# A change to a kernel

A Trainium2 kernel in raw Bass. Each change is traced through the code before it is run; then its result is given, and at the end why.

## The inputs

From the reference program:

~~~python
D_MODEL = 1024
BATCH = 1
SEQ = 256
DEPTH = 2
N_MIXERS = 3
BLOCK = 128
NORM_EPS = 1e-6
SB_HEADS = 16
SB_HEAD_DIM = 64
SB_WIDTH = SB_HEADS * SB_HEAD_DIM
MLA_HEADS = 8
MLA_NOPE_DIM = 128
MLA_ROPE_DIM = 64
MLA_QK_DIM = MLA_NOPE_DIM + MLA_ROPE_DIM
MLA_V_DIM = 128
MLA_Q_RANK = 256
MLA_KV_RANK = 128
MLA_WIDTH = MLA_HEADS * MLA_V_DIM
ROPE_THETA = 10000.0
SWA_HEADS = 16
SWA_KV_HEADS = 4
SWA_GROUP = SWA_HEADS // SWA_KV_HEADS
SWA_HEAD_DIM = 64
SWA_WINDOW = 128
SWA_WIDTH = SWA_HEADS * SWA_HEAD_DIM
DEPTH_2 = 1
GRID_W = 64
CTX_LEN = 256
N_MOD = 6
EPS = 1e-6
NEG_INF = -1e30
D_MIX = D_MODEL
NA_HEAD_DIM = 64
D_NA = D_MIX // 2
NA_HEADS = D_NA // NA_HEAD_DIM
NA_WIN_H = 8
NA_WIN_W = 16
RPB_H = 2 * NA_WIN_H - 1
RPB_W = 2 * NA_WIN_W - 1
D_HY = D_MIX // 4
HY_ORDER = 2
HY_SHORT = 3
HY_EMB = 33
HY_FILT = 64
HY_FAST_DECAY = 0.3
HY_SLOW_DECAY = 1.5
HY_TARGET = 1e-2
D_CF = D_MIX - D_NA - D_HY
CF_KERNEL = 31
D_IN = 3 * D_NA + (HY_ORDER + 1) * D_HY + 2 * D_CF
def setup_inputs(seed=0):
    out = dict(first_inputs(seed))
    for name, value in second_inputs(seed + 1).items():
        if name != "x":
            out[name + "_2"] = value
    return out
def setup_inputs(seed=0):
    import zlib
    import numpy as np
    out = dict(_drawn_inputs(seed))
    spreads = {}
    factors = {'l0_norm': 4.179,
     'l1_norm': 8.0,
     'l1_q_a_norm': 8.0,
     'l1_kv_a_norm': 8.0,
     'l1_q_head_norm': 8.0,
     'l1_k_head_norm': 8.0,
     'ctx_2': 2.844,
     'b_mod_2': 4.706,
     'norm1_g_2': 8.0,
     'norm2_g_2': 28.059,
     'na_rpb_2': 64.0,
     'hy_short_b_2': 21.529,
     'hy_filt_b1_2': 8.0,
     'hy_filt_freq_2': 8.0,
     'hy_filt_b2_2': 8.0,
     'cf_dw_b_2': 64.0,
     'cf_ln_g_2': 200.0,
     'cf_ln_b_2': 200.0,
     'final_norm_g_2': 25.26,
     'cf_dw_w_2': 3.109}
    for name, (base, spread) in spreads.items():
        noise = np.random.default_rng([zlib.crc32(name.encode()), seed]).standard_normal(out[name].shape)
        drawn = base * np.exp(spread * noise) if base else spread * noise
        out[name] = jnp.asarray(drawn.astype(out[name].dtype))
    for name, factor in factors.items():
        out[name] = (out[name] * factor).astype(out[name].dtype)
    return out
~~~

## The kernel

This version passes the check below. Parts that the changes do not touch are left out, as marked.

~~~python
# ... lines 1 to 4 stand in the diff
from concourse import mybir
F32 = mybir.dt.float32
ALU = mybir.AluOpType
ACT = mybir.ActivationFunctionType
AX = mybir.AxisListType
T = 256
D = 1024
NEG = -1e30
NSLOT = 6
SLOT = 4096
TWO_PI = 2.0 * math.pi
MAGIC = 1.5 * 2.0 ** 23
COLS = {}
def _cols_layout():
    at = 0
    for name, n in [("l0_norm", 8), ("l1_norm", 8), ("q_a", 2), ("kv_a", 1), ("gq", 1), ("gk", 1),
                    ("b_mod", 48), ("norm1", 8), ("norm2", 8), ("final", 8), ("c", 16),
                    ("sw", 18), ("sb", 6), ("bd", 4), ("cw", 62), ("cb", 2), ("lng", 2), ("lnb", 2)]:
        COLS[name] = (at, n)
        at += n
    return at
NCOL = _cols_layout()
# ... lines 27 to 43 stand in the diff
    def tensor_scalar(self, *a, **k):
        return lambda e: e.tensor_scalar(*a, **k)
    def tensor_tensor(self, *a, **k):
        return lambda e: e.tensor_tensor(*a, **k)
    def scalar_tensor_tensor(self, *a, **k):
        return lambda e: e.scalar_tensor_tensor(*a, **k)
    def tensor_copy(self, *a, **k):
        return lambda e: e.tensor_copy(*a, **k)
# ... lines 52 to 59 left out
    def max(self, *a, **k):
        return lambda e: e.max(*a, **k)
# ... lines 62 to 70 left out
class Queue:
    def __init__(self, name, sem):
        self.name, self.sem, self.n, self.items, self.seen = name, sem, 0, [], {}
# ... lines 74 to 84 left out
    def __call__(self, fn, *after):
        self.waits(after)
        self.n += 1
        self.items.append(("i", fn(REC), self.sem, 1))
        return (self.sem, self.n)
    def dma(self, fn, sem, *after):
        self.waits(after)
        self.items.append(("i", fn(REC), sem, 16))
    def more(self, fn):
        self.items.append(("m", fn(REC)))
class Buf:
    def __init__(self, ap):
        self.ap, self.free = ap, ()
# ... lines 98 to 100 left out
def _program(nc, I, O, ctx, level):
    def sb(name, n, p=128):
        return ctx.enter_context(nc.sbuf_tensor(name, [p, n], F32))
    def sem(name):
        return ctx.enter_context(nc.semaphore(name))
    pe = Queue("pe", sem("s_pe"))
    act = Queue("act", sem("s_act"))
    dve = Queue("dve", sem("s_dve"))
    pool = Queue("pool", sem("s_pool"))
# ... lines 110 to 127 stand in the diff
    sm = sb("sm", 256)
    rowg = sb("rowg", 128)
    rw = sb("rw", 128)
    fp = sb("fp", 3, 64)
    banks = [Buf(ctx.enter_context(nc.psum_tensor(f"ps{i}", [128, 512], F32))) for i in range(8)]
# ... lines 133 to 138 left out
    def c_(name, a=None, b=None):
        at, n = CONST[name]
        return CC[:, at + (a or 0):at + (n if b is None else b)]
    def p_(name, i=0, n=1):
        at, _ = COLS[name]
        return PC[:, at + i:at + i + n]
    def v3(t, c, w=T, at=0):
        return t[:, at:at + c * w].rearrange("p (c t) -> p c t", c=c)
    s_ld = {}
    def load(q, name, dst, src, *after):
        s = sem("s_ld_" + name)
# ... lines 150 to 167 stand in the diff
        return dst, (slot_sem[i], 16 * slot_uses[i]), i
    def done_with(i, *toks):
        slot_free[i] = toks
    def wview(w, a, n):
# ... lines 172 to 189 stand in the diff
        ko = []
        for c in range(nch):
            k3 = dve(lambda e, c=c: e.scalar_tensor_tensor(out(c), src(c), scale_of(c), sm_r, ALU.mult, ALU.mult),
                     k2, k_pc)
            if bias_of is not None:
# ... lines 195 to 200 stand in the diff
    def proj_T(W, kW, hsrc, kh, cols, nch, consume):
        for j0 in range(0, len(cols), 2):
            b = bank()
            js = cols[j0:j0 + 2]
            for n, j in enumerate(js):
                for c in range(nch):
                    first = n == 0 and c == 0
                    if c < nch - 1:
                        pe.waits([kW, kh[c]] + (list(b.free) if first else []))
                        pe.more(lambda e, n=n, j=j, c=c: mm(
                            e, b.ap[:, n * T:(n + 1) * T], W[:, c, j:j + 128], hsrc(c), c == 0, False))
                    else:
                        k = pe(lambda e, n=n, j=j, c=c: mm(
                            e, b.ap[:, n * T:(n + 1) * T], W[:, c, j:j + 128], hsrc(c), c == 0, True), kW, kh[c],
                            *(b.free if first else ()))
            b.free = consume(j0, b, k)
        return k
    def proj_tok(W, kW, hsrc, kh, t, a, n, nch, consume, order=None):
        b = bank()
        for c in range(nch):
            f = lambda e, c=c: mm(e, b.ap[:, 0:n], hsrc(c)[:, t * 128:(t + 1) * 128], W[:, c, a:a + n], c == 0, c == nch - 1)
            if c < nch - 1:
                pe.waits([kW, kh[c]] + (list(b.free) if c == 0 else []))
# ... lines 224 to 226 left out
        b.free = consume(b, k)
        return k
    fillers = []
    def fill(n=1):
        for _ in range(n):
            if fillers:
                fillers.pop(0)()
    def gate_T(W, kW, h_, kh, cols, nch, dst, ch0, k_free=()):
        ks = []
        def consume(j0, b, k):
            o = v3(dst, 8)[:, ch0 + j0:ch0 + j0 + 2, :]
            bb = b.ap[:, :].rearrange("p (c t) -> p c t", c=2)
            k1 = act(lambda e: e.activation(o, bb, ACT.Tanh, scale=0.5), k, *k_free)
            k2 = dve(lambda e: e.scalar_tensor_tensor(o, o, 1.0, bb, ALU.add, ALU.mult), k1)
            ks.append(k2)
# ... lines 242 to 250 stand in the diff
                    c = half * 4 + j0 + n
                    xc = xT[:, c * T:(c + 1) * T]
                    if scale_of is None:
                        kk = dve(lambda e, n=n, xc=xc: e.tensor_tensor(xc, b.ap[:, n * T:(n + 1) * T], xc, ALU.add), k, *k_extra)
                    else:
                        kk = dve(lambda e, n=n, xc=xc, c=c: e.scalar_tensor_tensor(
                            xc, b.ap[:, n * T:(n + 1) * T], scale_of(c), xc, ALU.mult, ALU.add), k, *k_extra)
                    kx[c] = kk
                return (kk,)
            k = proj_T(W, kW, u, ku, [0, 128, 256, 384], 8, consume)
# ... lines 261 to 271 stand in the diff
    cview = PC[:, COLS["c"][0]:COLS["c"][0] + 16].rearrange("p (c t) -> p c t", c=8)
    k_c0 = dve(lambda e: e.memset(sil[:, :], 0.0))
    k_c = act(lambda e: e.activation(s2, cview, ACT.Tanh, scale=0.5), k_pc, k_c0)
# ... lines 275 to 277 left out
    mtmp = Buf(BB[:, 0:512])
    def mod_piece(g, i):
        b = banks[5]
        def run():
            W, kW, slot = piece(I["w_mod_2"][0].rearrange("(c p) n -> p c n", p=128)[:, 2 * i:2 * i + 2, g * 2048:(g + 1) * 2048], 2, 2048)
            pe.waits([k_c, kW, *b.free])
# ... lines 284 to 292 left out
            if i == 3:
# ... lines 294 to 297 left out
                src = b.ap[:, :].rearrange("p (j q r) -> p q j r", j=4, q=4)[:, :, :, 0:2]
# ... lines 299 to 308 left out
    def m_(group, c, ctx_=0):
        j = (group * 8 + c) * 2 + ctx_
        return mod[:, j:j + 1]
    def hyena_filters():
# ... lines 313 to 323 left out
        kk = BB[0:64, 1280:1536]
# ... lines 325 to 350 left out
        ks = []
# ... lines 352 to 370 left out
        for dst, rhs, lhs in [(KA[:, 0, :], summ, lambda t: fw[:, t, 0:128]), (KA[:, 1, :], summ, lambda t: fw[:, t, 128:256]),
# ... lines 372 to 379 left out
            last.append(k)
            yield
        kz0 = pool(lambda e: e.memset(KB[0:1, 0, :], 0.0), last[2])
        k_spec.extend([kz0, *last])
    def kb0(t):
        return v3(CC, 2, 512, at=CONST["fwd"][0])[:, t, 256:384]
# ... lines 386 to 407 stand in the diff
    for half in range(2):
        W, kW, i = piece(wview(w, 2048 + half * 512, 512), 8, 512)
        for t in range(2):
            def consume(b, k, t=t, half=half):
                k2 = dve(lambda e: e.tensor_copy(V[:, t * 1024 + half * 512:t * 1024 + half * 512 + 512], b.ap[:, :]), k)
                kv[(t, half)] = k2
                return (k2,)
            k = proj_tok(W, kW, hc, kh, t, 0, 512, 8, consume)
        done_with(i, k)
    kg = []
    for half in range(2):
        W, kW, i = piece(wview(w, 3072 + half * 512, 512), 8, 512)
        k, ks = gate_T(W, kW, hc, kh, [0, 128, 256, 384], 8, G, half * 4)
        kg += ks
        done_with(i, k)
    for _ in hy_steps:
        pass
    act.items.append(("t", "natural_log_exp_and_others"))
    k_hdone = (pe.sem, pe.n)
    def sb_attention():
# ... lines 428 to 455 left out
                    k6 = pool(lambda e, a=a: e.tensor_tensor(L.ap[:, a:a + 128], L.ap[:, a:a + 128], c_("m01"), ALU.mult), k4, k_cc)
# ... lines 457 to 470 left out
        ku = []
        def stage_o(h0):
# ... lines 473 to 485 left out
            k3 = dve(lambda e: e.scalar_tensor_tensor(U[:, c * T:(c + 1) * T], b.ap[:, 0:256], 0.5,
                                                      G[:, c * T:(c + 1) * T], ALU.mult, ALU.mult), k, kg[c // 2], *k_spec)
            b.free = (k3,)
            ku.append(k3)
# ... lines 490 to 496 stand in the diff
            if 0 <= i - 2 < 8:
                stage_o(2 * i - 4)
        return ku
# ... lines 500 to 510 stand in the diff
    W, kW, i = piece(wview(w, 0, 448), 8, 448)
    lat = [S[:, 0:448], S[:, 448:896]]
    klat = []
    for t in range(2):
        def consume(b, k, t=t):
            k2 = act(lambda e: e.activation(lat[t], b.ap[:, 0:448], ACT.Copy), k, kh[-1])
            klat.append(k2)
# ... lines 518 to 529 stand in the diff
    latT = v3(R, 3, T)
    klt = []
    k_prev = None
    stat_k = []
    for t in range(2):
        k = act(lambda e, t=t: e.activation(sq[:, 0:256], lat[t][:, 0:256], ACT.Square, accum_out=sm[:, 32 + 4 * t:33 + 4 * t]), klat[t])
        k = act(lambda e, t=t: e.activation(sq[:, 256:384], lat[t][:, 256:384], ACT.Square, accum_out=sm[:, 33 + 4 * t:34 + 4 * t]), k)
        k = act(lambda e, t=t: e.activation(sq[:, 384:448], lat[t][:, 384:448], ACT.Square, accum_out=sm[:, 34 + 4 * t:35 + 4 * t]), k)
        ka = dve(lambda e, t=t: e.tensor_scalar(sm[:, 40 + 4 * t:41 + 4 * t], sm[:, 32 + 4 * t:33 + 4 * t], 1.0 / 256, 1e-6, ALU.mult, ALU.add), k)
        kb = dve(lambda e, t=t: e.tensor_scalar(sm[:, 41 + 4 * t:42 + 4 * t], sm[:, 33 + 4 * t:34 + 4 * t], 1.0 / 128, 1e-6, ALU.mult, ALU.add), k)
        k2 = rsq(sm[:, 40 + 4 * t:42 + 4 * t], ka, kb)
# ... lines 541 to 546 stand in the diff
            b, o = (bq, j * T) if j < 2 else (bk, 0)
            k = pe(lambda e, t=t, j=j, b=b, o=o: e.transpose(b.ap[:, o + t * 128:o + t * 128 + 128], lat[t][:, j * 128:(j + 1) * 128], c_("ident")),
                   *stat_k[t], *(b.free if t == 0 else ()))
    klq = []
    for j in range(3):
        b, o = (bq, j * T) if j < 2 else (bk, 0)
# ... lines 553 to 562 stand in the diff
    qt = [S[:, 0:1536], U[:, 0:1536]]
    kt = [SCK[0], SCK[1]] if False else None
    ssq = sm[:, 64:96]
    kss = {}
    pe_rope = R[:, 3 * T:3 * T + 128]
    t1 = R[:, 4 * T:4 * T + 64]
    cosd = lambda t: c_("cosd", 64 * t, 64 * t + 64)
    sind = lambda t: c_("sind", 64 * t, 64 * t + 64)
    kpe = []
    for t in range(2):
# ... lines 573 to 575 left out
        ka = dve(lambda e, t=t, x_=x_, o=o: e.tensor_tensor(o, x_, cosd(t), ALU.mult), k)
        kb = dve(lambda e, t=t, x_=x_: e.tensor_tensor(t1[:, 0:32], x_[:, 32:64], sind(t)[:, 0:32], ALU.mult), k, *kpe[-1:])
        kc = dve(lambda e, t=t, x_=x_: e.tensor_tensor(t1[:, 32:64], x_[:, 0:32], sind(t)[:, 32:64], ALU.mult), k)
        kpe.append(dve(lambda e, o=o: e.tensor_tensor(o, o, t1, ALU.add), ka, kb, kc))
    qn = {}
    sqb = [Buf(R[:, 5 * T:5 * T + 512]), Buf(R[:, 7 * T:7 * T + 512])]
# ... lines 582 to 584 left out
    for t in range(2):
        for g in range(4):
            def consume(b, k, t=t, g=g):
                o = qt[t][:, g * 384:(g + 1) * 384]
                s = sqb[nsq[0] % 2]
                nsq[0] += 1
                k1 = act(lambda e: e.activation(o, b.ap[:, 0:384], ACT.Copy), k, kpe[0], kpe[1], klq[2])
                k2 = act(lambda e: e.activation(s.ap[:, 0:384], b.ap[:, 0:384], ACT.Square), k, *s.free)
                k3 = dve(lambda e: e.tensor_reduce(ssq[:, t * 8 + 2 * g:t * 8 + 2 * g + 2],
                                                   s.ap[:, 0:384].rearrange("p (h d) -> p h d", h=2), AX.X, ALU.add), k2)
                s.free = (k3,)
                k_qt[(t, g)] = (k1, k3)
                return (k1, k2)
# ... lines 598 to 601 left out
    for t in range(2):
# ... lines 603 to 610 left out
        ka = dve(lambda e, tm2=tm2, tmp=tmp, sb_=sb_: e.tensor_tensor(tm2[:, :, 0:32], tmp[:, :, 32:64], sb_(0, 32), ALU.mult), k, *kqr[-1:])
        kb = dve(lambda e, tm2=tm2, tmp=tmp, sb_=sb_: e.tensor_tensor(tm2[:, :, 32:64], tmp[:, :, 0:32], sb_(32, 64), ALU.mult), k)
        kc = dve(lambda e, tmp=tmp, cb_=cb_: e.tensor_tensor(tmp, tmp, cb_, ALU.mult), ka, kb)
        kqr.append(dve(lambda e, qv=qv, tmp=tmp, tm2=tm2: e.tensor_tensor(qv, tmp, tm2, ALU.add), kc, ka, kb))
    for s in sqb:
        s.free = (kqr[-1],)
    scq = sm[:, 96:112]
# ... lines 618 to 624 stand in the diff
        b = bank()
        for n in range(4):
            h, t = 2 * hp + n // 2, n % 2
            k = pe(lambda e, n=n, h=h, t=t, b=b: e.transpose(b.ap[:, n * 128:(n + 1) * 128], qt[t][:, h * 192:h * 192 + 128], c_("ident")),
                   k_qt[(t, h // 2)][0], *(b.free if n == 0 else ()))
        k = act(lambda e, hp=hp, b=b: e.activation(A[:, 2 * hp * T:(2 * hp + 2) * T], b.ap[:, :], ACT.Copy, scale=p_("gq")), k)
        b.free = (k,)
        k_qnT[hp] = k
    qr2 = R[:, 5 * T:5 * T + 512]
    for t in range(2):
# ... lines 635 to 639 left out
        kk = dve(lambda e, b=b, t=t: e.tensor_copy(qrT[:, :, t * 128:(t + 1) * 128], b.ap[:, :].rearrange("p (c t) -> p c t", c=4)), k, (pe.sem, pe.n))
        b.free = (kk,)
        k_qrT[(t, 0)] = kk
        k_qrT[(0, 1)] = k
    k_r2 = k
    ktk = [S[:, 0:1024], U[:, 0:1024]]
    ssk = sm[:, 80:96]
    k_kt = {}
    kvv = {}
    trans_done = (pe.sem, pe.n)
    for t in range(2):
        for g in range(4):
            def consume(b, k, t=t, g=g):
                bb = b.ap[:, :].rearrange("p (h d) -> p h d", h=2)
                o = ktk[t][:, g * 256:(g + 1) * 256].rearrange("p (h d) -> p h d", h=2)
                vv = V[:, t * 1024 + g * 256:t * 1024 + (g + 1) * 256].rearrange("p (h d) -> p h d", h=2)
                s = sqb[nsq[0] % 2]
                nsq[0] += 1
                k1 = act(lambda e: e.activation(o, bb[:, :, 0:128], ACT.Copy), k, trans_done, *kqr)
                k2 = act(lambda e: e.activation(s.ap[:, 0:256].rearrange("p (h d) -> p h d", h=2), bb[:, :, 0:128], ACT.Square), k, *s.free, k_r2)
                k3 = dve(lambda e: e.tensor_reduce(ssk[:, t * 8 + 2 * g:t * 8 + 2 * g + 2],
                                                   s.ap[:, 0:256].rearrange("p (h d) -> p h d", h=2), AX.X, ALU.add), k2)
                k4 = dve(lambda e: e.tensor_copy(vv, bb[:, :, 128:256]), k)
                s.free = (k3,)
                k_kt[(t, g)] = (k1, k3)
                kvv[(t, g)] = k4
# ... lines 666 to 694 stand in the diff
        b = bank()
        for n in range(4):
            h, t = 2 * hp + n // 2, n % 2
            k = pe(lambda e, n=n, h=h, t=t, b=b: e.transpose(b.ap[:, n * 128:(n + 1) * 128], ktk[t][:, h * 128:h * 128 + 128], c_("ident")),
                   knorm[t], *(b.free if n == 0 else ()))
        k = act(lambda e, hp=hp, b=b: e.activation(A[:, (8 + 2 * hp) * T:(8 + 2 * hp + 2) * T], b.ap[:, :], ACT.Copy, scale=p_("gk")), k)
        b.free = (k,)
        k_knT[hp] = k
    k_alltr = (pe.sem, pe.n)
    def mla_attention():
# ... lines 705 to 709 left out
        ku = []
# ... lines 711 to 753 left out
        def stage_o(h):
# ... lines 755 to 757 left out
            pe.more(lambda e: mm(e, b.ap[:, 0:256], V[:, h * 128:(h + 1) * 128], q.ap[:, 0:256], True, True, True))
            k = pe(lambda e: mm(e, b.ap[:, 128:256], V[:, 1024 + h * 128:1024 + (h + 1) * 128], q.ap[:, 256:384], False, True, True))
            q.free = (k,)
            k3 = dve(lambda e: e.scalar_tensor_tensor(U[:, h * T:(h + 1) * T], b.ap[:, 0:256], 0.5, G[:, h * T:(h + 1) * T], ALU.mult, ALU.mult),
                     k, kg[h // 2], k_alltr)
            b.free = (k3,)
            ku.append(k3)
# ... lines 765 to 771 stand in the diff
                stage_o(i - 3)
# ... lines 773 to 778 stand in the diff
    k_rw = load(sp, "rw", rw[:, :].rearrange("p (c e) -> p c e", c=8), I["router_w_2"][0].rearrange("(c p) e -> p c e", p=128))
    wmask = A[:, 15 * T:16 * T]
    gs = sm[:, 192:216]
    modv = mod[:, :].rearrange("p (g c t) -> p g c t", g=6, t=2)
    def gain(j, group, col, name):
        return dve(lambda e: e.scalar_tensor_tensor(gs[:, 8 * j:8 * j + 8], modv[:, group, :, col], 1.0, p_(name, 0, 8),
                                                    ALU.add, ALU.mult), k_pc, k_mod[group // 2])
    def sc_(c):
# ... lines 787 to 804 stand in the diff
    CF = A[:, 12 * T:12 * T + 572].rearrange("p (c t) -> p c t", c=2)
    CT = v3(R, 6)
    cy = v3(R, 2, T, at=6 * T)
    kz1 = pool(lambda e: e.memset(HU[:, :, 0:1], 0.0), k_old)
    kz1 = pool(lambda e: e.memset(HU[:, :, 257:258], 0.0), k_old)
    kz2 = pool(lambda e: e.memset(CF[:, :, 0:15], 0.0), k_old)
    kz2 = pool(lambda e: e.memset(CF[:, :, 271:286], 0.0), k_old)
# ... lines 812 to 830 left out
    for a, n in ((1536, 512), (2048, 512), (2560, 256)):
        W, kW, i = piece(wview(w, a, n), 8, n)
# ... lines 833 to 836 left out
    for c in range(6):
        kk = dve(lambda e, c=c: e.tensor_scalar(CT[:, c, :], HU[:, c, 0:256], p_("sw", 3 * c), p_("sb", c), ALU.mult, ALU.add), k_hu[c], kz1, k_old)
        for j in (1, 2):
            kk = dve(lambda e, c=c, j=j: e.scalar_tensor_tensor(CT[:, c, :], HU[:, c, j:j + 256], p_("sw", 3 * c + j), CT[:, c, :], ALU.mult, ALU.add), kk)
# ... lines 841 to 850 left out
    for src, off, a, sc in ((0, 0, 0, 0.125), (0, 4, 512, 1.0), (1, 8, 512, 1.0)):
        if src == 0:
            W, kW, i = piece(wview(w, a, 512), 8, 512)
        def consume(j0, b, k, off=off, sc=sc):
            k2 = act(lambda e: e.activation(qkT[:, off + j0:off + j0 + 2, :], b.ap[:, :].rearrange("p (c t) -> p c t", c=2), ACT.Copy, scale=sc),
                     k, *k_cf)
            k_q[off + j0] = k_q[off + j0 + 1] = k2
            return (k2,)
        hs, kk = (sc_, khc) if src else (hc, kh)
        k = proj_T(W, kW, hs, kk, [0, 128, 256, 384], 8, consume)
        done_with(i, k)
    W, kW, i = piece(wview(w, 1024, 512), 8, 512)
    k_v = []
    for t in range(4):
        def consume(b, k, t=t):
            k2 = act(lambda e: e.activation(V[:, t * 512:(t + 1) * 512], b.ap[:, :], ACT.Copy), k, k_old)
            k_v.append(k2)
            return (k2,)
        k = proj_tok(W, kW, sc_ if t >= 2 else hc, khc if t >= 2 else kh, t % 2, 0, 512, 8, consume)
    done_with(i, k)
    k_proj = k
    rota[0] = 6
    bias = [Buf(BB[:, i * 512:(i + 1) * 512]) for i in range(4)]
    for b_ in bias:
        b_.free = (k_old,)
    bsem = [sem(f"s_bias{i}") for i in range(4)]
    buse = [0] * 4
    k_bias = {}
    rpb = I["rpb"]
    def load_bias(h):
        b = bias[h % 4]
        for r in range(4):
            src = bass.AP(rpb.tensor, h * 465 + (7 - r) * 31 + 15 - 63, [[1, 64], [31, 4], [1, 64]])
            dst = b.ap[64 * (r % 2):64 * (r % 2) + 64, (r // 2) * 256:(r // 2) * 256 + 256].rearrange("p (a c) -> p a c", a=4)
            sp.dma(lambda e: e.dma_start(dst, src), bsem[h % 4], *b.free)
# ... lines 886 to 891 left out
    fwd = v3(CC, 2, 512, at=CONST["fwd"][0])
    inv = v3(CC, 4, 256, at=CONST["inv"][0])
    KA, KB, KC = v3(SPEC, 2, 512), v3(SPEC, 2, 512, at=1024), SPEC[:, 2048:2560]
    kmix = [None] * 8
# ... lines 896 to 944 left out
        kmix[4], kmix[5] = kn
# ... lines 946 to 956 left out
        b.free = (ky[1],)
# ... lines 958 to 963 left out
        b.free = (k,)
# ... lines 965 to 1058 left out
    for s_ in steps:
        for _ in s_:
            pass
    if level == 25:
        s5 = sem("s_dbg")
        sp.dma(lambda e: e.dma_start(O["dbg"], U[:, :]), s5, *kmix)
# ... lines 1065 to 1071 stand in the diff
    mark("route")
    k_old = (pe.sem, pe.n)
    kh, _ = rms_T(xc, 8, D, kx, lambda c: gs[:, 16 + c:17 + c], hc, lambda c: m_(3, c))
    b = bank()
    for t in range(2):
        for c in range(8):
            k = pe(lambda e: mm(e, b.ap[:, t * 16:(t + 1) * 16], hc(c)[:, t * 128:(t + 1) * 128], rw[:, c * 16:(c + 1) * 16], c == 0, c == 7),
# ... lines 1079 to 1084 left out
    k = dve(lambda e: e.tensor_tensor(a3, b3, mx[:, 0:2].unsqueeze(2).broadcast_to([128, 2, 16]), ALU.subtract), k)
    b.free = (k,)
    k = act(lambda e: e.activation(aff, aff, ACT.Exp), k)
    k = dve(lambda e: e.tensor_reduce(mx[:, 2:4], a3, AX.X, ALU.add), k)
    k = dve(lambda e: e.reciprocal(mx[:, 2:4], mx[:, 2:4]), k)
    k_aff = dve(lambda e: e.tensor_tensor(a3, a3, mx[:, 2:4].unsqueeze(2).broadcast_to([128, 2, 16]), ALU.mult), k)
    b = bank()
    for t in range(2):
        k = pe(lambda e: e.transpose(b.ap[0:16, t * 128:(t + 1) * 128], a3[:, t, :], c_("ident")), k_aff, *b.free)
    w0 = BB[0:16, 0:256]
    sel = BB[0:16, 256:512]
    slot = BB[0:16, 512:768]
    m8 = BB[0:16, 768:800]
    k = dve(lambda e: e.tensor_copy(w0, b.ap[0:16, 0:256]), k)
    b.free = (k,)
    k_ht = []
    for t in range(2):
        for c0 in (0, 4):
            b = bank()
            for c in range(c0, c0 + 4):
                kk = pe(lambda e: e.transpose(b.ap[:, (c - c0) * 128:(c - c0 + 1) * 128], hc(c)[:, t * 128:(t + 1) * 128], c_("ident")), kh[c], *b.free)
            kk = act(lambda e: e.activation(V[:, t * 1024 + c0 * 128:t * 1024 + c0 * 128 + 512], b.ap[:, :], ACT.Copy), kk, k_old)
            b.free = (kk,)
            k_ht.append(kk)
# ... lines 1109 to 1117 left out
    GM = v3(S, 2, 512)
    gx = [Buf(S[:, 1024 + i * T:1024 + (i + 1) * T]) for i in range(2)]
    k_gm = []
    io = c_("iota").unsqueeze(1).broadcast_to([128, 16, 32])
    ko_ = (act.sem, act.n)
    for t in range(2):
        g3 = GM[:, t, :].rearrange("p (e j) -> p e j", e=16)
        k2 = dve(lambda e: e.tensor_tensor(g3, b.ap[:, t * 16:(t + 1) * 16].unsqueeze(2).broadcast_to([128, 16, 32]), io, ALU.is_equal), k1, k_old, kh[0])
        k_gm.append(k2)
    b.free = (k2,)
    xe = v3(A, 8, 512)
    k_xe = []
    for c in range(8):
        b = bank()
        for t in range(2):
            k = pe(lambda e: mm(e, b.ap[:, :], V[:, t * 1024 + c * 128:t * 1024 + (c + 1) * 128], GM[:, t, :], t == 0, t == 1),
                   k_gm[t], *k_ht, *b.free)
        if c % 2:
            k = act(lambda e: e.activation(xe[:, c, :], b.ap[:, :], ACT.Copy), k, k_old)
        else:
            k = dve(lambda e: e.tensor_copy(xe[:, c, :], b.ap[:, :]), k, k_old)
        b.free = (k,)
        k_xe.append(k)
    mark("moe")
    sg = [Buf(R[:, i * T:(i + 1) * T]) for i in range(2)]
    hs = [Buf(G[:, i * 512:(i + 1) * 512]) for i in range(2)]
    ht = [Buf(G[:, (2 + i) * 512:(3 + i) * 512]) for i in range(2)]
    ysb = Buf(U[:, 0:1024])
    for x_ in hs + ht + sg + gx + [ysb]:
        x_.free = (k_old,)
    W1, W3, W2 = I["expert_w1_2"][0], I["expert_w3_2"][0], I["expert_w2_2"][0]
    rowv = lambda w_: w_.rearrange("(c p) n -> p c n", p=128)
    yb, gb = banks[4:6], banks[6:8]
    ksc = []
    def scatter(ex, ky):
        s_ = sg[ex % 2]
# ... lines 1154 to 1162 left out
        ysb.free = (k,)
        s_.free = (k,)
    prev = None
    for ex in range(16):
        a_, u_ = banks[2 * (ex % 2)], banks[2 * (ex % 2) + 1]
        for w_, b in ((W1, a_), (W3, u_)):
            for i4 in range(4):
                W, kW, i = piece(rowv(w_[ex])[:, 2 * i4:2 * i4 + 2, :], 2, 2048)
                pe.waits([kW, *k_xe, *b.free])
                for c in range(2):
                    for q in range(4):
                        fn = lambda e: mm(e, b.ap[32 * q:32 * q + 32, :], xe[:, 2 * i4 + c, ex * 32:ex * 32 + 32],
                                          W[:, c, q * 512:(q + 1) * 512], i4 == 0 and c == 0, i4 == 3 and c == 1, True)
                        if c == 1 and q == 3:
                            k = pe(fn)
                        else:
                            pe.more(fn)
                done_with(i, k)
            if w_ is W1:
                ka = k
        h_ = hs[ex % 2]
        k1 = act(lambda e: e.activation(h_.ap, a_.ap[:, :], ACT.Tanh, scale=0.5), ka, *h_.free)
        k2 = dve(lambda e: e.scalar_tensor_tensor(h_.ap, h_.ap, 1.0, a_.ap[:, :], ALU.add, ALU.mult), k1)
        k3 = dve(lambda e: e.scalar_tensor_tensor(h_.ap, h_.ap, 0.5, u_.ap[:, :], ALU.mult, ALU.mult), k2, k)
        a_.free, u_.free = (k2,), (k3,)
# ... lines 1188 to 1192 left out
        h_.free = (k,)
        t_ = ht[ex % 2]
        k4 = act(lambda e: e.activation(t_.ap, b.ap[:, :], ACT.Copy), k, *t_.free)
        b.free = (k4,)
# ... lines 1197 to 1199 left out
        for t in range(2):
            src = GM[:, t, ex * 32:(ex + 1) * 32].unsqueeze(1).broadcast_to([128, 4, 32])
# ... lines 1202 to 1204 left out
        g_.free = (k,)
        k5 = act(lambda e: e.activation(s_.ap, b.ap[:, 0:256], ACT.Copy), k, *s_.free)
        b.free = (k5,)
        for fq in range(4):
            W, kW, i = piece(rowv(W2[ex])[:, 4 * fq:4 * fq + 4, :], 4, 1024)
            pe.waits([kW, k4, *yb[0].free, *yb[1].free])
# ... lines 1211 to 1219 left out
        t_.free = (k,)
        ky = []
        for half in range(2):
# ... lines 1223 to 1232 left out
    ko, _ = rms_T(xc, 8, D, kx, lambda c: p_("final", c), oT)
    xout = []
    for half in range(2):
        s = sem(f"s_out{half}")
# ... lines 1237 to 1242 left out
def finish(nc, L):
    I, O = L["I"], L["O"]
    sp, sem = L["sp"], L["sem"]
    if "xout" not in L:
        s = sem("s_out")
        xT = L["xT"]
        sp.dma(lambda e: e.dma_start(O["out"].rearrange("(c p) t -> p c t", p=128), xT[:, :].rearrange("p (c t) -> p c t", c=8)), s, *L["kx"])
        sp.items.append(("w", s, 16))
        if L["level"] == 0:
            s2 = sem("s_out2")
# ... lines 1253 to 1255 left out
    def emit(q, eng):
        for it in q.items:
            if it[0] == "w":
                eng.wait_ge(it[1], it[2])
# ... lines 1260 to 1263 left out
            else:
                it[1](eng).then_inc(it[2], it[3])
# ... lines 1266 to 1280 left out
def _constants():
# ... lines 1282 to 1292 left out
    half = 32
    inv = (np.float32(10000.0) ** (-np.arange(half, dtype=np.float32) / np.float32(half))).astype(np.float32)
# ... lines 1295 to 1310 left out
    c["nyq"] = np.concatenate([ny[:128], ny[128:]], 1)
    wt = np.where(k == 0, 1.0, 2.0)[:, None] / 512
    Gre = wt * np.cos(th.T)
    Gim = -(2.0 / 512) * np.sin(th.T)
    Gim[0] = alt / 512
# ... lines 1316 to 1322 stand in the diff
    t = np.arange(T, dtype=np.float32)[:, None] / np.float32(T - 1)
    fb = np.linspace(1e-4, 15, 16, dtype=np.float32)[None, :]
    angf = (fb * np.float32(TWO_PI) * np.arange(T, dtype=np.float32)[:, None] / np.float32(T)).astype(f)
# ... lines 1326 to 1337 left out
def _cols(inp):
    out = np.zeros((128, NCOL), np.float32)
    def put(name, a):
        at, n = COLS[name]
# ... lines 1342 to 1362 left out
def kernel(**inputs):
# ... lines 1364 to 1366 left out
    consts, zfeat, decay, wmask = _constants()
# ... lines 1368 to 1381 left out
    ins = {n: nc.dram_tensor(f"in_{n}", a.shape, F32, kind="ExternalInput").ap() for n, a in arr.items()}
    outs = {"out": nc.dram_tensor("out_0", (D, T), F32, kind="ExternalOutput").ap()}
    if LEVEL == 25:
        outs["dbg"] = nc.dram_tensor("dbg_0", (128, 8 * T), F32, kind="ExternalOutput").ap()
    build_program(nc, ins, outs, LEVEL)
    r = _run(nc, [{f"in_{n}": a for n, a in arr.items()}], core_ids=[0])
    got = np.asarray(r.results[0]["out_0"])
# ... lines 1389 to 1391 stand in the diff
~~~

## The check

Each version is built for the chip and then run in the instruction-level simulator with its race detector on. The run must end, and the outputs must be finite and agree with the reference within bounds. A version can fail by a data race, a semaphore race, a deadlock, NaN or inf, wrong values, a read of memory that it has not written, or a refusal by the build. The simulator fills memory that was never written with NaN and refuses most reads of bytes that still belong to an earlier tile.

## Change 1, to the kernel above

~~~diff
--- before.py
+++ after.py
@@ -1,4 +1,5 @@
 import math
+from collections import deque
 from contextlib import ExitStack
 import numpy as np
 import concourse.bass as bass
@@ -27,17 +28,19 @@
 CONST = {}
 def _const_layout():
     at = 0
-    for name, n in [("ident", 128), ("ntri", 128), ("nones", 128), ("m01", 128),
+    for name, n in [("nones", 128), ("ident", 128), ("ntri", 128), ("m01", 128),
                     ("cap", 384), ("caus", 128), ("iota", 32), ("cosd", 128), ("sind", 128),
-                    ("fwd", 1024), ("nyq", 256), ("inv", 1024), ("half", 1), ("flip", 128)]:
+                    ("flip", 128), ("fwd", 1024), ("nyq", 256), ("inv", 1024)]:
         CONST[name] = (at, n)
         at += n
     return at
 NCONST = _const_layout()
 class Recorder:
     def matmul(self, *a, **k):
+        CNT[1] += 1
         return lambda e: e.matmul(*a, **k)
     def transpose(self, *a, **k):
+        CNT[0] += 1
         return lambda e: e.transpose(*a, **k)
     def activation(self, *a, **k):
         return lambda e: e.activation(*a, **k)
@@ -110,18 +113,21 @@
     sp = Queue("sp", None)
     out_sems = []
     ring = [sb(f"ring{i}", SLOT) for i in range(NSLOT)]
+    late = [sb(f"late{i}", n) for i, n in enumerate((16 * T, 18 * T, NCONST + 11 * T))]
     xT = sb("xT", 8 * T)
     hT = sb("hT", 8 * T)
-    A = sb("A", 16 * T)
+    A = late[0]
     V = sb("V", 8 * T)
     G = sb("G", 8 * T)
     U = sb("U", 8 * T)
     S = sb("S", 8 * T)
-    CC = sb("CC", NCONST)
+    CC = late[2][:, 0:NCONST]
     PC = sb("PC", NCOL)
-    SPEC = sb("SPEC", 10 * T)
-    BB = sb("BB", 8 * T)
-    R = sb("R", 11 * T)
+    SPEC = late[1][:, 0:10 * T]
+    BB = late[1][:, 10 * T:18 * T]
+    R = late[2][:, NCONST:NCONST + 11 * T]
+    at = CONST["fwd"][0]
+    ring += [late[1][:, 0:SLOT], late[2][:, at:at + SLOT], late[0][:, 0:SLOT]]
     b16 = ctx.enter_context(nc.sbuf_tensor("b16", [128, 256], mybir.dt.bfloat16))
     identb, causb = b16[:, 0:128], b16[:, 128:256]
     mod = sb("mod", 96)
@@ -150,18 +156,19 @@
         q.dma(lambda e: e.dma_start(dst, src), s, *after)
         s_ld[name] = (s, 16)
         return s_ld[name]
-    k_x = load(act, "x", v3(xT, 8), I["xT"].rearrange("(c p) t -> p c t", p=128))
+    xv = I["xT"].rearrange("(c p) t -> p c t", p=128)
+    k_xh = [load(act, f"x{i}", v3(xT, 4, at=1024 * i), xv[:, 4 * i:4 * i + 4, :]) for i in range(2)]
+    k_on = load(sp, "ones", CC[:, 0:128], I["consts"][:, 0:128])
     k_pc = load(sp, "pc", PC[:, :], I["cols"])
-    k_cc = load(sp, "cc", CC[:, :], I["consts"])
     def mark(name):
-        MARKS.append((name, sum(1 for it in pe.items if it[0] != "w")))
-    slot_sem = [sem(f"s_ring{i}") for i in range(NSLOT)]
-    slot_uses = [0] * NSLOT
-    slot_free = [()] * NSLOT
-    next_slot = [0]
+        MARKS.append((name, CNT[0], CNT[1]))
+    slot_sem = [sem(f"s_ring{i}") for i in range(NSLOT + 3)]
+    slot_uses = [0] * (NSLOT + 3)
+    slot_free = [()] * (NSLOT + 3)
+    order = deque(range(NSLOT))
     def piece(src, c, n):
-        i = next_slot[0] % NSLOT
-        next_slot[0] += 1
+        i = order.popleft()
+        order.append(i)
         dst = ring[i][:, 0:c * n].rearrange("p (c n) -> p c n", c=c)
         sp.dma(lambda e: e.dma_start(dst, src), slot_sem[i], *slot_free[i])
         slot_uses[i] += 1
@@ -172,18 +179,20 @@
         return w.rearrange("(c p) n -> p c n", p=128)[:, :, a:a + n]
     mm = lambda e, o, l, r, st, sp_=True, sk=False: e.matmul(o, l, r, start=st, stop=sp_, skip_group_check=sk)
     def rsq(ap, *k):
+        act.items.append(("t", "sqrt_and_others"))
         k = act(lambda e: e.activation(ap, ap, ACT.Sqrt), *k)
+        act.items.append(("t", "exp_and_others"))
         return dve(lambda e: e.reciprocal(ap, ap), k)
-    def rms_T(src, nch, dim, k_src, scale_of, out, bias_of=None, eps=1e-6, scr=None, k_scr=()):
+    def rms_T(src, nch, dim, k_src, scale_of, out, bias_of=None, eps=1e-6, scr=None, k_scr=(), nfill=0):
         scr = scr if scr is not None else v3(S, 8)
         b = bank()
         ks = []
         for c in range(nch):
             ks.append(act(lambda e, c=c: e.activation(scr[:, c, :], src(c), ACT.Square),
-                          *(k_src if c == 0 else ()), *(k_scr if c == 0 else ())))
+                          k_src[c], *(k_scr if c == 0 else ())))
         for c in range(nch):
             k = pe(lambda e, c=c: mm(e, b.ap[:, 0:T], c_("nones"), scr[:, c, :], c == 0, c == nch - 1),
-                   ks[c], *(b.free if c == 0 else ()), k_cc)
+                   ks[c], *(b.free if c == 0 else ()), k_on)
         k1 = dve(lambda e: e.tensor_scalar(sm_r, b.ap[:, 0:T], -1.0 / dim, eps, ALU.mult, ALU.add), k, *smr_free[0])
         b.free = (k1,)
         k2 = rsq(sm_r, k1)
@@ -195,6 +204,7 @@
                 k3 = act(lambda e, c=c: e.activation(out(c), out(c), ACT.Identity, bias=bias_of(c)), k3)
             ko.append(k3)
         smr_free[0] = (k3,) if bias_of is None else (ko[-1], (dve.sem, dve.n))
+        fill(nfill)
         return tuple(ko), k
     sm_r = R[:, 10 * T:11 * T]
     smr_free = [()]
@@ -242,9 +252,9 @@
             return (k2,)
         k = proj_T(W, kW, h_, kh, cols, nch, consume)
         return k, ks
-    def out_proj(w, u, ku, scale_of, k_extra=(), hook=None):
+    def out_proj(ws, u, ku, scale_of, k_extra=(), hook=None):
         for half in range(2):
-            W, kW, i = piece(wview(w, half * 512, 512), 8, 512)
+            W, kW, i = ws[half]
             def consume(j0, b, k, half=half):
                 kk = None
                 for n in range(2):
@@ -261,11 +271,16 @@
             done_with(i, k)
             if half == 0 and hook is not None:
                 hook()
+    def halves(w):
+        return [piece(wview(w, half * 512, 512), 8, 512) for half in range(2)]
     def xc(c):
         return xT[:, c * T:(c + 1) * T]
     def hc(c):
         return hT[:, c * T:(c + 1) * T]
-    kx = [k_x] * 8
+    kx = [k_xh[0]] * 4 + [k_xh[1]] * 4
+    w = I["l0_w_in"]
+    first = [piece(wview(w, a, 256), 8, 256) for a in (0, 256)]
+    k_cc = load(sp, "cc", CC[:, 128:], I["consts"][:, 128:])
     sil = BB[:, 1792:2048]
     sil3 = sil[:, :].rearrange("p (c t) -> p c t", c=8)
     s2 = sil3[:, :, 0:2]
@@ -386,22 +401,23 @@
     k_spec = []
     kh, _ = rms_T(xc, 8, D, kx, lambda c: p_("l0_norm", c), hc, scr=v3(A, 8))
     hy_steps = hyena_filters()
-    next(hy_steps)
     mark("l0")
     w = I["l0_w_in"]
     kq = {}
     qk = v3(A, 16)
     for grp, (a, sc) in enumerate(((0, 0.125), (1024, 1.0))):
         for half in range(2):
-            W, kW, i = piece(wview(w, a + half * 512, 512), 8, 512)
+            ws = first if grp == half == 0 else [piece(wview(w, a + half * 512, 512), 8, 512)]
             def consume(j0, b, k, grp=grp, half=half, sc=sc):
                 ch = grp * 8 + half * 4 + j0
                 o = A[:, ch * T:(ch + 2) * T]
                 k2 = act(lambda e: e.activation(o, b.ap[:, :], ACT.Copy, scale=sc), k)
                 kq[ch] = kq[ch + 1] = k2
                 return (k2,)
-            k = proj_T(W, kW, hc, kh, [0, 128, 256, 384], 8, consume)
-            done_with(i, k)
+            for j, (W, kW, i) in enumerate(ws):
+                k = proj_T(W, kW, hc, kh, [0, 128, 256, 384][:W.shape[2] // 128], 8,
+                           consume if j == 0 else lambda j0, b, k: consume(j0 + 2, b, k))
+                done_with(i, k)
             next(hy_steps, None)
             next(hy_steps, None)
     kv = {}
@@ -490,7 +506,8 @@
         for i in range(8 + 2):
             if i < 8:
                 stage_z(2 * i)
-            fill()
+            if i in (0, 8):
+                fill()
             if 0 <= i - 1 < 8:
                 stage_c(2 * i - 2)
                 stage_c(2 * i - 1)
@@ -500,11 +517,11 @@
     mark("l0attn")
     ku = sb_attention()
     mark("l0out")
-    out_proj(I["l0_w_out"], lambda c: U[:, c * T:(c + 1) * T], ku, None)
+    out_proj(halves(I["l0_w_out"]), lambda c: U[:, c * T:(c + 1) * T], ku, None)
     if level == 1:
         return finish(nc, locals())
     mark("l1")
-    kh, _ = rms_T(xc, 8, D, kx, lambda c: p_("l1_norm", c), hc)
+    kh, _ = rms_T(xc, 8, D, kx, lambda c: p_("l1_norm", c), hc, nfill=2)
     k_b16 = act(lambda e: e.activation(causb, c_("caus"), ACT.Copy), act(lambda e: e.activation(identb, c_("ident"), ACT.Copy), k_cc))
     k_rowg = load(sp, "rowg", rowg[:, :], I["rowg"].broadcast_to([128, 128]))
     w = I["l1_w_in"]
@@ -518,12 +535,6 @@
             return (k2,)
         k = proj_tok(W, kW, hc, kh, t, 0, 448, 8, consume)
     done_with(i, k)
-    kg = []
-    for half in range(2):
-        W, kW, i = piece(wview(w, 448 + half * 512, 512), 8, 512)
-        k, ks = gate_T(W, kW, hc, kh, [0, 128, 256, 384], 8, G, half * 4)
-        kg += ks
-        done_with(i, k)
     sq = S[:, 1024:1472]
     st_ = sm[:, 32:64]
     latT = v3(S, 3, T, at=1472 - 192)
@@ -541,6 +552,13 @@
         ka = dve(lambda e, t=t: e.tensor_scalar(lat[t][:, 0:256], lat[t][:, 0:256], sm[:, 40 + 4 * t:41 + 4 * t], None, ALU.mult), k2)
         kb = dve(lambda e, t=t: e.tensor_scalar(lat[t][:, 256:384], lat[t][:, 256:384], sm[:, 41 + 4 * t:42 + 4 * t], None, ALU.mult), k2)
         stat_k.append((ka, kb))
+    kg = []
+    def gate(half):
+        W, kW, i = piece(wview(w, 448 + half * 512, 512), 8, 512)
+        k, ks = gate_T(W, kW, hc, kh, [0, 128, 256, 384], 8, G, half * 4)
+        kg.extend(ks)
+        done_with(i, k)
+    gate(0)
     bq, bk = bank(), bank()
     for t in range(2):
         for j in range(3):
@@ -553,10 +571,8 @@
         g = p_("q_a", j) if j < 2 else p_("kv_a")
         klq.append(dve(lambda e, j=j, b=b, o=o, g=g: e.tensor_scalar(latT[:, j, :], b.ap[:, o:o + T], g, None, ALU.mult), k))
     bq.free = bk.free = (klq[-1],)
-    fill()
     mark("l1q")
     Wq, kWq, iq = piece(I["l1_w_uq"].rearrange("(c p) n -> p c n", p=128), 2, 1536)
-    Wk, kWk, ik = piece(I["l1_w_ukv"].unsqueeze(1), 1, 2048)
     qnT, knT = v3(A, 8), v3(A, 8, T, at=8 * T)
     qrT = v3(hT, 4)
     krT = v3(hT, 4, T, at=4 * T)
@@ -618,7 +634,8 @@
     k = dve(lambda e: e.tensor_scalar(scq, ssq[:, 0:16], 1.0 / 192, 1e-6, ALU.mult, ALU.add), k_qt[(1, 3)][1], k_qt[(0, 3)][1])
     k = rsq(scq, k)
     k_scq = dve(lambda e: e.tensor_scalar(scq, scq, 192.0 ** -0.5, None, ALU.mult), k)
-    fill()
+    gate(1)
+    Wk, kWk, ik = piece(I["l1_w_ukv"].unsqueeze(1), 1, 2048)
     k_kh = kh
     k_qnT, k_qrT = {}, {}
     for hp in range(4):
@@ -666,29 +683,30 @@
                 return (k1, k2, k4)
             k = proj_tok(Wk, kWk, lambda c: latT[:, 2, :], [klq[2]], t, g * 512, 512, 1, consume)
     done_with(ik, k)
+    fill(2)
     rk = sm[:, 112:128]
     k_knT = {}
-    krb = R[:, 5 * T:5 * T + 512]
-    kk_prev = None
-    knorm = []
-    krd = {}
-    for t in range(2):
-        k = dve(lambda e, t=t: e.tensor_scalar(rk[:, 8 * t:8 * t + 8], ssk[:, 8 * t:8 * t + 8], sm[:, 34 + 4 * t:35 + 4 * t], 1.0 / 192, ALU.add, ALU.mult), k_kt[(t, 3)][1])
-        k = dve(lambda e, t=t: e.tensor_scalar(rk[:, 8 * t:8 * t + 8], rk[:, 8 * t:8 * t + 8], 1e-6, None, ALU.add), k)
-        k = rsq(rk[:, 8 * t:8 * t + 8], k)
+    krb = [R[:, 5 * T:5 * T + 512], R[:, 7 * T:7 * T + 512]]
+    knorm, krd = [], []
+    for t in range(2):
+        k = dve(lambda e: e.tensor_scalar(rk[:, 8 * t:8 * t + 8], ssk[:, 8 * t:8 * t + 8], sm[:, 34 + 4 * t:35 + 4 * t], 1.0 / 192, ALU.add, ALU.mult), k_kt[(t, 3)][1])
+    k = dve(lambda e: e.tensor_scalar(rk, rk, 1e-6, None, ALU.add), k)
+    k_rk = rsq(rk, k)
+    for t in range(2):
+        kr3 = krb[t].rearrange("p (h d) -> p h d", h=8)
+        pr = pe_rope[:, 64 * t:64 * t + 64].unsqueeze(1).broadcast_to([128, 8, 64])
         rb = rk[:, 8 * t:8 * t + 8].unsqueeze(2)
+        krd.append(dve(lambda e: e.tensor_tensor(kr3, pr, rb.broadcast_to([128, 8, 64]), ALU.mult), k_rk, k_r2, kpe[t],
+                       *[x for s in sqb for x in s.free]))
+    for t in range(2):
         kt3 = ktk[t].rearrange("p (h d) -> p h d", h=8)
-        ka = dve(lambda e, kt3=kt3, rb=rb: e.tensor_tensor(kt3, kt3, rb.broadcast_to([128, 8, 128]), ALU.mult), k, *[k_kt[(t, g)][0] for g in range(4)])
-        kr3 = krb.rearrange("p (h d) -> p h d", h=8)
-        pr = pe_rope[:, 64 * t:64 * t + 64].unsqueeze(1).broadcast_to([128, 8, 64])
-        kb = dve(lambda e, kr3=kr3, rb=rb, pr=pr: e.tensor_tensor(kr3, pr, rb.broadcast_to([128, 8, 64]), ALU.mult), k, k_r2, kpe[t],
-                 *([krd[0]] if t else []), *[x for s in sqb for x in s.free])
-        knorm.append(ka)
+        rb = rk[:, 8 * t:8 * t + 8].unsqueeze(2)
+        knorm.append(dve(lambda e: e.tensor_tensor(kt3, kt3, rb.broadcast_to([128, 8, 128]), ALU.mult), k_rk, *[k_kt[(t, g)][0] for g in range(4)]))
+    for t in range(2):
         b = bank()
         for n in range(4):
-            k = pe(lambda e, n=n, b=b: e.transpose(b.ap[:, n * 128:(n + 1) * 128], krb[:, n * 128:(n + 1) * 128], c_("ident")), kb, *(b.free if n == 0 else ()))
-        krd[t] = k
-        kk = dve(lambda e, b=b, t=t: e.tensor_copy(krT[:, :, t * 128:(t + 1) * 128], b.ap[:, :].rearrange("p (c t) -> p c t", c=4)), k)
+            k = pe(lambda e: e.transpose(b.ap[:, n * 128:(n + 1) * 128], krb[t][:, n * 128:(n + 1) * 128], c_("ident")), krd[t], *(b.free if n == 0 else ()))
+        kk = act(lambda e: e.activation(krT[:, :, t * 128:(t + 1) * 128], b.ap[:, :].rearrange("p (c t) -> p c t", c=4), ACT.Copy), k)
         b.free = (kk,)
         k_knT[("r", t)] = kk
     for hp in range(4):
@@ -765,7 +783,8 @@
         for i in range(8 + 3):
             if i < 8:
                 stage_s(i)
-            fill()
+            if i in (0, 1, 8):
+                fill()
             if 0 <= i - 2 < 8:
                 stage_t(i - 2)
             if 0 <= i - 3 < 8:
@@ -773,6 +792,7 @@
         return ku
     mark("mla")
     ku = mla_attention()
+    ws = halves(I["l1_w_out"])
     k_s = (act.sem, act.n), (dve.sem, dve.n), (pe.sem, pe.n)
     k_ctx = load(sp, "ctx", v3(S, 8), I["ctxT"].rearrange("(c p) t -> p c t", p=128), *k_s)
     k_wm = load(sp, "wm", A[:, 15 * T:16 * T], I["wmask"], *k_s)
@@ -787,18 +807,19 @@
         return S[:, c * T:(c + 1) * T]
     state = {}
     def ctx_norm():
-        fill(12)
-        kg_ = [gain(0, 1, 0, "norm1"), gain(1, 1, 1, "norm1"), gain(2, 4, 0, "norm2")]
+        fill(max(0, len(fillers) - 8))
+        kg_ = [gain(0, 1, 0, "norm1"), gain(1, 1, 1, "norm1")]
         state["gain"] = kg_
         state["khc"], _ = rms_T(sc_, 8, D, [k_ctx] * 8, lambda c: gs[:, 8 + c:9 + c], sc_, lambda c: m_(0, c, 1),
                                 scr=v3(A, 8), k_scr=k_s)
     mark("l1out")
-    out_proj(I["l1_w_out"], lambda c: U[:, c * T:(c + 1) * T], ku, None, hook=ctx_norm)
+    out_proj(ws, lambda c: U[:, c * T:(c + 1) * T], ku, None, hook=ctx_norm)
     if level == 2:
         return finish(nc, locals())
     khc = state["khc"]
     k_old = (pe.sem, pe.n)
-    kh, _ = rms_T(xc, 8, D, kx, lambda c: gs[:, c:c + 1], hc, lambda c: m_(0, c), scr=v3(A, 8), k_scr=(k_old, *khc))
+    kh, _ = rms_T(xc, 8, D, kx, lambda c: gs[:, c:c + 1], hc, lambda c: m_(0, c), scr=v3(A, 8), k_scr=(k_old, *khc), nfill=12)
+    k_gain = gain(2, 4, 0, "norm2")
     w = I["w_in_2"][0]
     mark("l2")
     HU = G[:, 0:6 * 258].rearrange("p (c t) -> p c t", c=6)
@@ -1065,7 +1086,7 @@
         sp.items.append(("w", s5, 16))
         return finish(nc, locals())
     mark("l2out")
-    out_proj(I["w_out_2"][0], lambda c: U[:, c * T:(c + 1) * T], kmix, lambda c: m_(2, c))
+    out_proj(halves(I["w_out_2"][0]), lambda c: U[:, c * T:(c + 1) * T], kmix, lambda c: m_(2, c))
     mark("end")
     if level == 3:
         return finish(nc, locals())
@@ -1316,7 +1337,6 @@
     g = np.concatenate([Gre, Gim], 0)
     c["inv"] = np.concatenate([g[i * 128:(i + 1) * 128] for i in range(4)], 1)
     c["flip"] = (p[:, None] // 64 * 64 + 63 - p[:, None] % 64 == p[None, :]).astype(f)
-    c["half"] = np.full((128, 1), -0.5)
     out = np.zeros((128, NCONST), np.float32)
     for name, (at, n) in CONST.items():
         out[:, at:at + n] = c[name].astype(np.float32)
@@ -1389,3 +1409,4 @@
     return np.ascontiguousarray(got.T)[None]
 LEVEL = 99
 MARKS = []
+CNT = [0, 0]
~~~

### Trace

1. Hunks in order.
- `deque` import; `CONST` reordered ("nones" first, "flip" before "fwd", "half" removed); `CNT` counters in the Recorder.
- `late` tensors back A, SPEC, BB, CC and R; `ring` gains three aliases.
- x loads in two halves, CC in two; the `piece` rotation uses `order`.
- `rsq` adds two table items; `rms_T` takes `k_src[c]`, `k_on`, `nfill`.
- `out_proj` takes pieces loaded beforehand through `halves`.
- First weight pieces are 256 columns wide; `next(hy_steps)` is removed.
- Fillers are respaced in both attentions, the l1 norm, after ukv, `ctx_norm` and the l2 norm.
- The l1 gate is split; krb gets two buffers; krT is copied by ACT.
- `gain(2, ...)` moves behind the l2 norm.

2. Layout. nones is 0..127, ident 128, ntri 256, m01 384, cap 512, caus 896, iota 1024, cosd 1056, sind 1184, flip 1312, fwd 1440, nyq 2464, inv 2720; NCONST = 3744. `late[2]` is 3744 + 2816 = 6560 columns. The alias 1440..5535 fits. `late[1]` is 4608 wide, so 0..4095 fits; `late[0]` is exactly 4096. Total SBUF only shrinks by the removed "half" column. No visible line puts slots 6, 7 or 8 into `order`, so no aliased DMA is issued. A printed use of "half" is absent; omitted lines cannot settle more.

3. Is CC read before it lands? `k_on` loads 0..127, exactly nones. Norm matmuls wait `k_on`. The other columns come by `k_cc`. PE no longer acquires `k_cc` in the first norm. The printed `k6` and `k_b16` wait `k_cc`, but the hyena matmuls' wait lines are left out, so this place gives no verdict.

4. x halves: `kx` is four tokens of half 0, four of half 1. Each Square waits its chunk's token; chunk 4 waits `k_xh[1]`. Final residual updates wait PE results derived from all chunks. Closed.

5. Ring. Initial pieces take slots 0 and 1, and `first` is consumed by grp 0 half 0. Widths 256 give `[0,128]`; the second piece calls consume with j0 = 2, hence channels 2,3. Six slots rotate as before. `halves` holds two slots; `ctx_norm` can issue a few more before half 1 is consumed. Their waits refer to already queued work. At most four fillers are forced there. No cycle results.

6. Table items: sqrt is selected for Sqrt, then exp, which the Trainium skill (ScalarE: Activation LUTs) states also holds tanh. The logarithm set is selected after layer 0's norm and gates. Square, Copy and Identity are the remaining norm functions. No wrong set is seen.

7. l1 gate 1 reads hT through `hc`. qrT overwrites hT later, waiting on `(pe.sem, pe.n)` of transposes queued after gate 1. The Trainium skill (TensorE: Matmul & The Clock Gate) says MATMULs complete in program order. The WAR is ordered.

8. K normalization. Two tensor_scalar writes fill rk columns 0..7 and 8..15. The 16-column add waits the second token, whose count includes the first. krb[0] is R 5T..7T, krb[1] is R 7T..9T; they do not overlap sm_r at 10T. `krd` waits `k_rk`, `k_r2`, `kpe[t]` and both sqb frees. PE waits krd[t] and ACT copies afterward. ACT may read PSUM and write SBUF. This change holds.

9. Fillers. `mod_piece(g, i)` covers 2048 columns and two row chunks: g = 0..2, i = 0..3 would make twelve; the construction of the list is left out. The `i == 3` branch uses mtmp = `BB[:, 0:512]`. Old schedule: ten calls in sb attention, one before l1q, one after scq: all twelve precede MLA. New: two in sb, two in the l1 norm, two after ukv, three in MLA, total nine. Three remain. `ctx_norm` calls `fill(max(0, 3 - 8))`, zero. The l2 norm's `nfill=12` then runs g = 2, i = 1,2,3.

10. Does consumption of mod remain ordered? g = 0 ends at filler four, before gains 0 and 1. g = 1 ends at filler eight, in MLA. `gain(2, 4, ...)` waits `k_mod[2]` after the last filler. DVE thereby holds later token values before `m_(2, c)` is read. The l2 norm's own shift is group 0. Values are ready.

11. Does the late mtmp use remain ordered against the next owner of BB? Printed code takes `k_old = (pe.sem, pe.n)` before the l2 `rms_T`; the last three fillers are queued after that token. Later `bias = [Buf(BB[:, i * 512:(i + 1) * 512]) ...]` and `b_.free = (k_old,)`. Bias 0 is exactly mtmp. `load_bias` issues `sp.dma(..., *b.free)`, so its explicit wait covers work before the last fillers only. Formerly that covered all mtmp users.

12. Could SP learn the order from ring waits? After the last filler piece m3, pieces are three for columns 1536..2815, two for q/k, one for V: six. The first five reuse the slots before m3; the sixth reuses m3's slot and waits its `done_with` token. If that token is the mod matmul's, the copy into mtmp and the PE transposes reading it still come afterward. SP never waits a newer token before bias 0. The exact `done_with` position is in omitted lines, as is any redefinition of `k_old`; with printed lines only, nothing orders the bias DMA behind mtmp's final copy and transpose. DMA descriptors do not wait on semaphores themselves, so only the issuer's waits help.

13. Step 5 on slots needs one refinement: the six-piece distance is just one short of a token from the first l2 projection, which would have covered the transposes. Thus the ring does not supply the missing edge.

14. Weighing. Bounds, constants and K math close. Hidden PE waits on `k_cc` are a secondary risk. The strongest fault is BB columns 0..511: the last modulation fold and the bias 0 DMA are unordered, though intervening projection work may hide it in time. The race detector would be expected to report that pair before any value comparison; an omitted ordering line is the main way to a pass.

Verdict before the run: it fails with a data race (chance of passing: 39 in 100).

### Result

The version failed with a data race.

~~~text
RaceCondition: Single-core race (core 0)
WRITE(late1) without proper synchronization with prior op WRITE(late1) that updates s_bias0 to 16, but this WRITE only waited on s_bias0 >= 0. The prior op is SDMA packets on HWDGE queue of SP (qSPDynamicHW) engines 0,1,2,3,4,5,6,7,8,9,10,11,12,13,14,15 (#49 on engine 0).
Prior Instruction I-130 :  SP DMACopy out=[dt.float32@late1_set+2560:[[4608, 64], [64, 4], [1, 64]]] in=[dt.float32@in_rpb_set+169:[[1, 64], [31, 4], [1, 64]]] queue=qSPDynamicHW mode=Copy oob_is_err=True cce_op=AluOpType.bypass single_packet=False ant_dge_precooked=False  update:S[s_bias0]+=16
Current Instruction I-1143 : ACT Activation wait:S[s_pe]>=264 out=[dt.float32@late1_set+2560:[[4608, 128], [1, 512]]] in=[dt.float32@ps5_set:[[512, 128], [1, 512]], 0, 1, 0] func=ActivationFunctionType.Copy  update:S[s_act]++1
~~~

## Trying a fix

Step 11 found this fault. The message's prior I-130 is the SP load of `in_rpb` into `late1` from column 2560, bias 0; current I-1143 is the ACT copy from `ps5` into `mtmp`. The repair must make bias loads follow the last filler; `k_gain`, which waits `k_mod[2]`, supplies that. Bias 3 likewise overlaps `sil`.

~~~diff
--- before.py
+++ after.py
@@ -894,5 +894,5 @@
     bias = [Buf(BB[:, i * 512:(i + 1) * 512]) for i in range(4)]
     for b_ in bias:
-        b_.free = (k_old,)
+        b_.free = (k_old, k_gain)
     bsem = [sem(f"s_bias{i}") for i in range(4)]
     buse = [0] * 4
~~~

SP now waits for a DVE token behind the last modulation fold, so the copy into `mtmp`, its reads and the matmuls that read `sil` likely all precede every bias load. The filler weight pieces stand earlier in the SP queue, so no wait cycle arises. The left-out fold is assumed to set `k_mod[2]` after its last read of `mtmp`. A fault in the later expert phase may still have been hidden by this stop, but the printed waits there look sound. Chance of passing: 83 in 100.

The patched version passed the check.

The pass confirms that bias loads held behind `k_gain` meet no fault that the check sees; the patched version was not run on a chip. The patch cures the reported race. It gives up starting any bias load before the last fold, also for buffers 1 and 2, which lie outside `mtmp` and `sil`. A wait on `k_proj`, which was not tried, would also order the loads if the last read of `mtmp` is made by the PE; the lines that settle this are left out. That `k_mod[2]` follows the last read of `mtmp` is a guess at left-out lines, which the forecast marks as assumed.

## Why change 1 failed

In the passing kernel ten `fill()` calls in `sb_attention`, one before `l1q` and one after `k_scq` could already queue twelve pieces, and `fill(12)` in `ctx_norm` would have taken any left over, all before `k_old` was taken.

The rule comes from the code: in this kernel a reused buffer's token, or another wait or an explicit drain ahead of the reuse, must cover its last user. The Trainium skill (DMA: Bandwidth & Descriptors) adds that only the issuing sequencer waits, so a chip could mix bias and modulation bytes too.

The trace in hindsight. Steps 11 and 12 decided it, and they hold. Step 9's count of twelve pieces, the `done_with` position and the final transposes rested on left-out lines. The reported race shows that no left-out line supplied the edge, and the patched version's pass fits the view that a token behind the last fold does. The PE waits on `k_cc`, doubted in step 3, are unchanged in the patched version, which passed the simulator.

To carry over. When deferred work is moved past a saved queue token, check each buffer that the deferred work reads or writes against every later access, by a DMA or by an engine, that only that older token orders.
